# A change to a kernel

A Trainium2 kernel in raw Bass. Each change is traced through the code before it is run; then its result is given, and at the end why.

## The inputs

From the reference program:

~~~python
D_MODEL = 1024
BATCH = 1
SEQ = 128
DEPTH = 1
DEC_BATCH = 1
DEC_SEQ = 512
PAST_LEN = 128
GRID_W = 64
NA_HEADS = 8
NA_HEAD_DIM = 64
NA_WIDTH = NA_HEADS * NA_HEAD_DIM
NA_KH = 8
NA_KW = 16
NA_QB = 16
NA_KB = NA_QB + NA_KW
NA_SCALE = NA_HEAD_DIM ** -0.5
Q_BLOCK = 128
M_HEADS = 4
M_DK = 128
M_DV = 128
M_WIDTH = M_HEADS * M_DV
M_CHUNK = 128
M_SCALE = M_DK ** -0.5
M_F_BIAS_LO = 3.0
M_F_BIAS_HI = 6.0
CONV_WIDTH = 512
CONV_K = 3
D_FF = ((8 * D_MODEL // 3 + 255) // 256) * 256
N_BRANCH = 3
N_MOD = 6
EPS = 1e-6
NEG = -1e30
SPLITS = ([NA_WIDTH] * 3
          + [M_HEADS * M_DK, M_HEADS * M_DK, M_WIDTH, M_WIDTH, 2 * M_HEADS, 2 * M_HEADS]
          + [CONV_WIDTH] * 3
          + [N_BRANCH * D_MODEL])
D_IN = sum(SPLITS)
SPLIT_IDX = np.cumsum(SPLITS)[:-1].tolist()
kernel_name = 'hybrid_na_mlstm_conv_diffusion_step'
~~~

The reference program's inputs, by name, type and shape:

~~~text
x_prompt: float32 [1, 128, 1024]
x_sample: float32 [1, 512, 1024]
c: float32 [1, 1024]
cache_k: float32 [1, 1, 8, 128, 64]
cache_v: float32 [1, 1, 8, 128, 64]
state_C: float32 [1, 1, 2, 4, 128, 128]
state_n: float32 [1, 1, 2, 4, 128]
state_m: float32 [1, 1, 2, 4]
c_ctx: float32 [1024]
w_ada: float32 [1, 1024, 6144]
b_ada: float32 [1, 6144]
g_pre_mix: float32 [1, 1024]
g_post_mix: float32 [1, 1024]
g_pre_ffn: float32 [1, 1024]
g_post_ffn: float32 [1, 1024]
w_in: float32 [1, 1024, 8208]
b_gate: float32 [1, 3072]
m_b_i: float32 [1, 2, 4]
m_b_f: float32 [1, 2, 4]
na_rpb: float32 [1, 8, 15, 31]
m_norm_g: float32 [1, 512]
conv_w: float32 [1, 3, 512]
w_br_na: float32 [1, 512, 1024]
w_br_m: float32 [1, 512, 1024]
w_br_cv: float32 [1, 512, 1024]
w_out: float32 [1, 1024, 1024]
w_ffn_gate: float32 [1, 1024, 2816]
w_ffn_up: float32 [1, 1024, 2816]
w_ffn_down: float32 [1, 2816, 1024]
~~~

## The kernel

This version passes the check below. Parts that the changes do not touch are left out, as marked.

~~~python
import concourse.bass as bass
from concourse import mybir
from contextlib import ExitStack
F32 = mybir.dt.float32
F32R = mybir.dt.float32r
ALU = mybir.AluOpType
ACT = mybir.ActivationFunctionType
X = mybir.AxisListType.X
P = 128
D = 1024
KD = D // P
CTX, LAT = 128, 512
T = LAT + CTX
HT = T // 2
TT = T // P
EPS = 1e-6
HEADS, DH = 8, 64
GRID, ROWS = 64, LAT // 64
QB, KB, KW = 16, 32, 16
NQB = GRID // QB
KSTART = [min(max(j * QB - KW // 2, 0), GRID - KB) for j in range(NQB)]
SHIFT = [16 - (j * QB - KSTART[j]) for j in range(NQB)]
BTYPE = [0, 1, 1, 2]
NKEY = ROWS * KB + CTX
MH, DK = 4, 128
CH = LAT // P
RW = 36
FF = 2816
FK = FF // P
UW = 256
BIG = 1e30
ROOM = 212832
NA_SCALE = DH ** -0.5
M_SCALE = DK ** -0.5
C_NAQ, C_NAK, C_NAV, C_MQ, C_MK, C_MV, C_MO, C_MIF = 0, 512, 1024, 1536, 2048, 2560, 3072, 3584
C_CB, C_CC, C_CX, C_GATE = 3600, 4112, 4624, 5136
R_BADA, R_GPM, R_GPF, R_BG, R_MG, R_CW, R_C = 0, 48, 56, 64, 88, 92, 104
NROWS = 120
DOWN_TILES = [2] + [4] * ((FK - 2) // 4)
DOWN_FIRST = [sum(DOWN_TILES[:i]) for i in range(len(DOWN_TILES))]
# ... lines 41 to 76 left out
UNITS = weight_units()
BLOCKS_HELD = 4
FIRST_ADA = 8
def parts_of(n):
    kind, _, kc, w = UNITS[n]
    if n < FIRST_ADA:
        return 0
    return 1 if kind == "mif" else kc * w // 1024
BLOCKS = [(n, p) for n in range(len(UNITS)) for p in range(parts_of(n))]
BLOCK_OF = {np_: b for b, np_ in enumerate(BLOCKS)}
def block_shape(b):
    kind, _, kc, w = UNITS[BLOCKS[b][0]]
    if kind == "br":
        return 4, UW
    if kind in ("v", "mv", "out", "down"):
        return 2, 512
    return KD, P
UNIT_OF = {(k, w): n for n, (k, w, _, _) in enumerate(UNITS)}
NA_UNITS = ([("lat", hp, j) for hp in (0, 1) for j in range(NQB)] + [("ctx", 0, 0)]
            + [("lat", hp, j) for hp in (2, 3) for j in range(NQB)] + [("ctx", 1, 0)])
ML_UNITS = []
# ... lines 98 to 100 left out
for st in range(CH):
# ... lines 102 to 104 left out
def is_ada(b):
    return UNITS[BLOCKS[b][0]][0] == "ada"
def drain_engine(kind, what):
    return "V" if kind in ("cx", "cb", "br", "mif", "ada_col", "ada_pair", "fu", "kout", "out", "down") else "A"
FIRST_DOWN = ([0, 1], [2, 3, 4])
def make_plan():
    plan, groups = [], []
    def group(kind, unit, *what, bank=None):
        g = len(groups)
        groups.append(dict(kind=kind, unit=unit, what=what, eng=drain_engine(kind, what),
                           bank=g % 4 if bank is None else bank))
        plan.append(("group", g))
        return g
    def tiles(n):
        kind = UNITS[n][0]
        for f in range(2 if kind != "mif" else 1):
            for h in range(2):
                yield lambda f=f, h=h: group(kind, n, f, h)
    ahead = [0]
    def use(n, *parts):
        split_to(BLOCK_OF[n, parts[0]] + BLOCKS_HELD)
        for p in parts:
            plan.append(("use", BLOCK_OF[n, p]))
    def split_to(end):
        while ahead[0] < min(end, len(BLOCKS)):
            b = ahead[0]
            ahead[0] += 1
            plan.append(("split", b))
            if is_ada(b):
                while len(pending) >= 2:
                    group("ada_col", pending.pop(0))
                plan.append(("use", b))
                group("ada_row", BLOCKS[b][0])
                pending.append(BLOCKS[b][0])
# ... lines 139 to 167 left out
    def first_rows(i):
        group("ada_row", 2 * i, bank=4)
        group("ada_row", 2 * i + 1, bank=5)
        group("ada_pair", 2 * i + 1, bank=6)
# ... lines 172 to 190 left out
    while UNITS[n][0] != "out":
# ... lines 192 to 220 left out
        if kind == "k":
            if which == 0:
                N = len(NA_UNITS)
# ... lines 224 to 266 left out
    def ff_group(k, i, f, h):
        group(k, UNIT_OF[(k, i)], f, h, bank=(4 if k == "fu" else 0) + 2 * h + f)
# ... lines 269 to 313 left out
FF_FIRST, FF_ROUNDS = 2, FK // 2 - 4
FF_BODY = PLAN[_rounds[FF_FIRST - 1]:_rounds[FF_FIRST]]
PROGRAM = PLAN[:_rounds[FF_FIRST - 1]] + [("ff_loop",)] + PLAN[_rounds[FF_FIRST - 1 + FF_ROUNDS]:]
GROUPS_A_ROUND = 8
DRAINS_A_ROUND = 4
assert BLOCKS_HELD == 4
def drains(eng, g):
    return sum(1 for x in GROUPS[:g + 1] if x["eng"] == eng)
def last_user(bank, g):
    prev = [i for i in range(g) if GROUPS[i]["bank"] == bank]
    return prev[-1] if prev else None
# ... lines 325 to 340 left out
def hi_ready(b):
    return sum(1 for i in range(b + 1) if not is_ada(i))
# ... lines 343 to 364 left out
STORED = list(dict.fromkeys(origin(b) for b in range(len(BLOCKS))))
STORED_AT = {o: i for i, o in enumerate(STORED)}
ADA = [n for n, u in enumerate(UNITS) if u[0] == "ada"]
def ada_slot(n):
    return ADA.index(n) % 2
RELEASE = [release_of(b) for b in range(len(BLOCKS))]
LAST = {}
for _g, _x in enumerate(GROUPS):
    LAST[(_x["kind"], UNITS[_x["unit"]][1] if _x["kind"] not in ("kout",) else 0, _x["what"])] = _g
def gid(kind, which, *what):
    return LAST[(kind, which, what)]
def program(nc, a, out, vline):
    ctx = ExitStack()
    with ctx:
        base = (nc.sbuf_base + 31) // 32 * 32
        ctx.enter_context(nc.sbuf_tensor("whole", [P, ROOM // 4], F32))
        def at(name, shape, offset, dt=F32):
            size = 4
            for n in shape[1:]:
                size *= n
            assert offset + size <= ROOM, name
            return nc.alloc_sbuf_tensor_at(name, shape, dt, offset=base + offset)
        def chain(start, *items):
            got = []
            for name, shape, dt in items:
                got.append(at(name, shape, start, dt))
                size = 4
                for n in shape[1:]:
                    size *= n
                start += (size + 31) // 32 * 32
            return got, start
        (raw, w_hi, w_lo, h_hi, h_lo), R0 = chain(
            0, ("raw", [P, BLOCKS_HELD, 1024], F32), ("w_hi", [P, BLOCKS_HELD, 1024], F32R),
            ("w_lo", [P, BLOCKS_HELD, 1024], F32R),
            ("h_hi", [P, KD, T], F32R), ("h_lo", [P, KD, T], F32R))
        (cst, cols, mod, half_bg, cond, small, adarow, gbias, neghalf), R1 = chain(
            R0, ("cst", [P, 736], F32), ("cols", [P, NROWS], F32), ("mod", [P, 4, KD, 2], F32),
            ("half_bg", [P, 24], F32), ("cond", [P, KD, 32], F32),
            ("small", [P, 64], F32), ("adarow", [P, 2, UW], F32), ("gbias", [RW, 3], F32),
            ("neghalf", [P, 8], F32))
        ident = cst[:, 0:128]
        mask_m = cst[:, 128:384].rearrange("p (d t) -> p d t", d=2)
        mask_na = cst[:, 384:480].rearrange("p (y k) -> p y k", y=3)
        sel = cst[:, 480:736].rearrange("p (c m) -> p c m", c=2)
        (naq, nak, vtok, kct, bm, braw, sx, pt), _e = chain(
            R1, ("naq", [P, 4, T], F32), ("nak", [P, 4, T], F32), ("vtok", [P, 10, 512], F32),
            ("kct", [P, 4, CTX], F32), ("bm", [P, 3, 2, NKEY], F32),
            ("braw", [P, 2, 512], F32), ("sx", [P, 2, 2, NKEY], F32), ("pt", [P, 2, 2, NKEY], F32))
        MQ = ROOM - 10240 * 3 - 10336
        assert _e <= MQ, _e
        (mq, mk, mv, att), _ = chain(
            MQ, ("mq", [P, MH, T], F32), ("mk", [P, MH, T], F32), ("mv", [P, TT, MH, 129], F32),
            ("att", [P, 4, T], F32))
        vst = at("vst", [P, CH, 512], _e - 2 * 6144)
        xt = at("xt", [P, TT, D], R1)
        xnt = at("xnt", [P, KD, T], R1 + 20480)
        junk = at("junk", [P, D], R1 + 40960 + 2048)
        ada0 = at("ada0", [P, FIRST_ADA, KD * UW], ROOM - FIRST_ADA * KD * UW * 4)
        (bo_hi, bo_lo, cl, cout, hsum, mnat, mcols, dec, e_sb, st_sb, kw_sb, tmp_sb, num_sb, merged, gt), _e = chain(
            R1, ("bo_hi", [P, 4, T], F32R), ("bo_lo", [P, 4, T], F32R), ("cl", [P, 8, 129], F32),
            ("cout", [P, 2, 2, 129], F32), ("hsum", [P, TT, 512], F32), ("mnat", [RW, T], F32),
            ("mcols", [P, TT, 4, 8], F32), ("dec", [P, 8, CH], F32), ("e_sb", [P, 2, 2, P], F32),
            ("st_sb", [P, 2, 2, P], F32), ("kw_sb", [P, 2, 2, P], F32), ("tmp_sb", [P, 2, 129], F32),
            ("num_sb", [P, 2, 129], F32), ("merged", [P, KD, T], F32), ("gt", [P, 2, T], F32))
        assert _e <= MQ, (_e, MQ)
        MG = _e - 5120 - 20480
        cu = at("cu", [P, 2, T], MG)
        t1 = at("t1", [P, 2, T], MG + 5120)
        ib = at("ib", [RW, T], R1 + 20480 * 2 + 2048)
        lf = at("lf", [RW, T], R1 + 20480 * 2 + 2048 + 2560)
        st = [at(f"stat{i}", [RW, T], R1 + 2560 * i) for i in range(7)]
        mo = at("mo", [P, MH, T], MQ)
        hmt = at("hmt", [P, MH, T], MQ + 10240)
        g1 = at("g1", [P, 2, D], MQ + 20480)
        bb1 = at("bb1", [P, 2, D], MQ + 20480 + 10336)
        g2 = at("g2", [P, 2, D], R1 + 20480)
        bb2 = at("bb2", [P, 2, D], R1 + 20480 + 8192)
        x1 = at("x1", [P, TT, D], R1)
        (xb, xn, junk2), _e = chain(
            R1 + 20480 + 8192 + 27648, ("xb", [P, 2, D], F32), ("xn", [P, 2, D], F32), ("junk2", [P, D], F32))
        h32 = at("h32", [P, 2, KD, P], _e)
        (ff, sg, y2, yb, yb_junk), _e = chain(
            R1 + 20480 + 8192, ("ff", [P, FK, T], F32), ("sg", [P, 4, HT], F32),
            ("y2", [P, TT, 512], F32), ("yb", [P, 2, 512], F32), ("yb_junk", [P, 512], F32))
        assert _e <= ROOM
        ps = ctx.enter_context(nc.psum_tensor("ps", [P, 8, 512], F32))
        A = [ps[:, 4 + i, :] for i in range(4)]
        def sem(name):
            return ctx.enter_context(nc.semaphore(name))
        def sems(names):
            return [sem(n) for n in names.split()]
        const_in, cols_in, kc_in, gb_in = sems("const_in cols_in kc_in gb_in")
        ada_in = [sem(f"ada_in{i}") for i in range(FIRST_ADA)]
        x_in = [sem(f"x_in{t}") for t in range(TT)]
        raw_in = [sem(f"raw_in{i}") for i in range(BLOCKS_HELD)]
        vc_in, br0_in, br_in, state_in = sems("vc_in br0_in br_in state_in")
        v_out, v_in = sems("v_out v_in")
        bc1_in, bc2_in = sems("bc1_in bc2_in")
        xb_in = sems("xb_in0 xb_in1")
        hi_done, lo_done = sems("hi_done lo_done")
        gemm_done, part_done, first_done, act_drain, dve_drain = sems("gemm_done part_done first_done act_drain dve_drain")
        act_order, dve_order, pool_order = sems("act_order dve_order pool_order")
        cond_zero, cond_rd = sems("cond_zero cond_rd")
        x_sq, x_rstd, x_nrm, x_tr = sems("x_sq x_rstd x_nrm x_tr")
        xt_dve, xt_act = sems("xt_dve xt_act")
        mod_in, h_aff, h_hid, h_lod = sems("mod_in h_aff h_hid h_lod")
        bias_rd, bias_zero, mv_ones = sems("bias_rd bias_zero mv_ones")
        na_sc, na_add, na_max, na_exp, na_prob, na_tr, na_pt, na_pv, na_out = sems(
            "na_sc na_add na_max na_exp na_prob na_tr na_pt na_pv na_out")
        f_neg, f_exp, f_ln, s_exp_in, s_exp, nat_rd, ms_tr, ms_rd, m_fin = sems(
            "f_neg f_exp f_ln s_exp_in s_exp nat_rd ms_tr ms_rd m_fin")
        ml_a, ml_dm, ml_e, ml_kw, ml_st, ml_b, ml_tmp, ml_c, ml_h = sems(
            "ml_a ml_dm ml_e ml_kw ml_st ml_b ml_tmp ml_c ml_h")
        conv_rd, bo_hid, bo_lod, merged_add = sems("conv_rd bo_hid bo_lod merged_add")
        mo_rd, hm_sq, hm_rstd, hm_nrm, hm_tr, hm_out = sems("mo_rd hm_sq hm_rstd hm_nrm hm_tr hm_out")
        mg_hid, mg_lod, y0_sq, y_sq, y_rstd, x1_rd = sems("mg_hid mg_lod y0_sq y_sq y_rstd x1_rd")
        x1_sq, x1_rstd, xn_rd, n2_tr, n2_ev, n2_hid, n2_lod = sems("x1_sq x1_rstd xn_rd n2_tr n2_ev n2_hid n2_lod")
        ffs_hi, ffs_lo, z0_sq, z_sq, z_rstd, fin_rd = sems("ffs_hi ffs_lo z0_sq z_sq z_rstd fin_rd")
        stored, c_out = sem("stored"), sems("c_out0 c_out1")
        block = ctx.enter_context(nc.Block())
        def half(h):
            return slice(h * HT, (h + 1) * HT)
        def tok(t):
            return slice(t * P, (t + 1) * P)
        def wait_release(eng, b, rnd=0):
            kind, value = RELEASE[b]
            eng.wait_ge(dict(gemm=gemm_done, part=part_done, first=first_done)[kind], value + GROUPS_A_ROUND * rnd)
        def wait_lo(eng, b, rnd=0):
            eng.wait_ge(lo_done, hi_ready(b) + BLOCKS_HELD * rnd)
        def block_of(buf, b):
            kc, w = block_shape(b)
            return buf[:, b % BLOCKS_HELD, :].rearrange("p (k w) -> p k w", k=kc)
        def weight(buf, n, k, f=0):
            kind = UNITS[n][0]
            if kind == "br":
                return block_of(buf, BLOCK_OF[n, 0])[:, k, f * P:(f + 1) * P]
            if kind in ("v", "mv", "out", "down"):
                per = block_shape(BLOCK_OF[n, 0])[0]
                return block_of(buf, BLOCK_OF[n, k // per])[:, k % per, :]
            return block_of(buf, BLOCK_OF[n, f])[:, k, :]
        def source(b, rnd=0):
            i = STORED_AT[origin(b)]
            return a["w_blocks"][bass.ds(i + rnd * BLOCKS_HELD, 1), :, :].rearrange("b p w -> p (b w)")
        def row_to_all(name, c0):
            return bass.AP(a[name].tensor, c0, [[0, P], [1, D]])
        def load_bias(eng, landed, hp):
            eng.dma_start(braw[:, :, :], a["rpb"][hp]).then_inc(landed, 16)
        @block.sync
        def _(sp):
            sp.dma_start(cols[:, :], a["cols"]).then_inc(cols_in, 16)
            def load(b, rnd=0):
                if b >= BLOCKS_HELD and is_ada(b - BLOCKS_HELD):
                    wait_release(sp, b - BLOCKS_HELD)
                elif b >= BLOCKS_HELD:
                    wait_lo(sp, b - BLOCKS_HELD, rnd)
                sp.dma_start(raw[:, b % BLOCKS_HELD, :], source(b, rnd)).then_inc(raw_in[b % BLOCKS_HELD], 16)
            def load_x(t):
                if t >= 2:
                    sp.wait_ge(x1_rd, t - 1)
                src = a["x_sample"][0, tok(t), :] if t < CH else a["x_prompt"][0]
                sp.dma_start(xb[:, t % 2, :], src).then_inc(xb_in[t % 2], 16)
            for t in range(TT):
                src = a["x_sample"][0, tok(t), :] if t < CH else a["x_prompt"][0]
                sp.dma_start(xt[:, t, :], src).then_inc(x_in[t], 16)
                if t == 0:
                    sp.dma_start(cst[:, :], a["consts"]).then_inc(const_in, 16)
            for i in range(4):
                for j in (2 * i, 2 * i + 1):
# ... lines 533 to 535 left out
            for step in PROGRAM:
# ... lines 537 to 555 left out
                elif step[0] == "ml" and step[1] == 1 and ML_UNITS[step[2]][0] == CH:
# ... lines 557 to 559 left out
                    sp.dma_start(out["C"][0, 0, dr, 2 * hp:2 * hp + 2].rearrange("h d e -> d h e"),
                                 cout[:, n % 2, :, 0:128]).then_inc(c_out[n % 2], 16)
                    sp.dma_start(out["n"][0, 0, dr, 2 * hp:2 * hp + 2].rearrange("h d -> d h"),
                                 cout[:, n % 2, :, 128], allow_slow_non_contiguous=True).then_inc(c_out[n % 2], 16)
                elif step[0] == "xload":
                    sp.wait_ge(mg_lod, KD)
# ... lines 566 to 574 left out
            sp.wait_ge(m_fin, 1)
            sp.dma_start(out["m"][0, 0, 0, :].rearrange("(h o) -> h o", o=1), small[0:4, 40:41]).then_inc(stored, 16)
            sp.dma_start(out["m"][0, 0, 1, :].rearrange("(h o) -> h o", o=1), small[32:36, 40:41]).then_inc(stored, 16)
            for s in c_out:
                sp.wait_ge(s, 64)
            sp.wait_ge(stored, 16 * (2 + TT + 2))
        @block.gpsimd
        def _(pool):
            seen = [0]
            def link(ins):
                seen[0] += 1
                ins.then_inc(pool_order, 1)
                pool.wait_ge(pool_order, seen[0])
            def rstd(dst, src, width, n):
                link(nc.gpsimd.tensor_scalar(dst, src, 1.0 / n, EPS, ALU.mult, ALU.add))
                return nc.gpsimd.tensor_tensor(dst, dst, neghalf[:, 0:width], ALU.pow)
            link(nc.gpsimd.memset(neghalf[:, :], -0.5))
            nc.gpsimd.memset(cond[:, :, :], 0.0).then_inc(cond_zero, 1)
            pool.dma_start(gbias[:, :], a["gbias"]).then_inc(gb_in, 16)
            for t in range(TT):
                pool.wait_ge(x_sq, t + 1)
                rstd(small[:, 8 + t:9 + t], small[:, t:t + 1], 1, D).then_inc(x_rstd, 1)
            def bias(hp):
                if hp == 0:
# ... lines 599 to 613 left out
            for step in PROGRAM:
# ... lines 615 to 623 left out
                elif step[0] == "vout":
                    for t in range(CH):
                        pool.wait_ge(act_drain, drains("A", gid("v", 0, t)))
                        pool.dma_start(vline[tok(t), :], vst[:, t, :]).then_inc(v_out, 16)
                    pool.wait_ge(v_out, 16 * CH)
                    for j in range(NQB):
# ... lines 630 to 680 left out
        def _(act):
            seen = [0]
            def link(ins):
                seen[0] += 1
                ins.then_inc(act_order, 1)
                act.wait_ge(act_order, seen[0])
            def split_hi(b, rnd=0):
                s = b % BLOCKS_HELD
                act.wait_ge(raw_in[s], 16 * (b // BLOCKS_HELD + 1) + 16 * rnd)
                if b >= BLOCKS_HELD:
                    wait_release(act, b - BLOCKS_HELD, rnd)
                ins = nc.scalar.activation(w_hi[:, s, :], raw[:, s, :], ACT.Copy)
                ins.then_inc(hi_done, 1)
            def branch_hi(src, last_group, ready, k0):
                act.wait_ge(gemm_done, last_group + 1)
                act.wait_ge(*ready)
                for k in range(4):
                    nc.scalar.activation(bo_hi[:, k, :], src[:, k, :], ACT.Copy).then_inc(bo_hid, 1)
            def first_ff_hi(t):
                act.wait_ge(gemm_done, gid("fu", FK // 2 - 1, 1, 0 if t in FIRST_DOWN[0] else 1) + 1)
                act.wait_ge(dve_drain, drains("V", gid("fu", 0, 1, 1)))
                n = DOWN_TILES[0]
                nc.scalar.activation(h_hi[:, 0:n, tok(t)], ff[:, 0:n, tok(t)], ACT.Copy).then_inc(ffs_hi, 1)
            def ff_hi(o):
                kc, k0 = DOWN_TILES[o % 6], DOWN_FIRST[o % 6]
                if o < 2:
                    act.wait_ge(gemm_done, gid("fu", FK // 2 - 1, 1, 1) + 1)
                else:
                    wait_release(act, BLOCK_OF[UNIT_OF[("down", divmod(o - 2, 6))], 0])
                act.wait_ge(dve_drain, drains("V", gid("fu", FK // 2 - 1, 1, 1)))
                o2 = 4 * (o % 2)
                for k, n in ((0, kc // 2), (kc // 2, kc - kc // 2)):
                    nc.scalar.activation(h_hi[:, o2 + k:o2 + k + n, :], ff[:, k0 + k:k0 + k + n, :],
                                         ACT.Copy).then_inc(ffs_hi, 1)
            def drain(g, rnd=0):
                x = GROUPS[g]
# ... lines 717 to 733 left out
                elif kind == "v":
                    t, = x["what"]
                    act.wait_ge(gemm_done, g + 1)
                    dst = vst[:, t, :] if t < CH else vtok[:, 8, :]
                    nc.scalar.activation(dst, ps[:, x["bank"], :], ACT.Copy).then_inc(act_drain, 1)
                elif kind in ("mq", "k", "mk"):
                    dst, sc = dict(mq=(mq, M_SCALE), k=(nak, 1.0), mk=(mk, 1.0))[kind]
                    f, h = x["what"]
                    act.wait_ge(gemm_done, g + 1)
                    nc.scalar.activation(dst[:, 2 * which + f, half(h)], bank, ACT.Copy, scale=sc).then_inc(act_drain, 1)
                elif kind == "mv":
                    t, = x["what"]
                    act.wait_ge(gemm_done, g + 1)
                    nc.scalar.activation(mv[:, t, :, 0:128], ps[:, x["bank"], :].rearrange("p (h d) -> p h d", h=MH),
                                         ACT.Copy).then_inc(act_drain, 1)
                elif kind == "cc":
                    f, h = x["what"]
                    act.wait_ge(gemm_done, g + 1)
                    act.wait_ge(conv_rd, 2 * which)
                    nc.scalar.activation(cu[:, f, half(h)], bank, ACT.Copy).then_inc(act_drain, 1)
                elif kind == "cb":
                    f, h = x["what"]
                    if h == 1:
                        act.wait_ge(dve_drain, drains("V", g))
                        act.wait_ge(ms_rd, 3)
                        nc.scalar.activation(bo_hi[:, 2 * which + f, :], t1[:, f, :], ACT.Copy).then_inc(bo_hid, 1)
                elif kind == "gate":
                    f, h = x["what"]
# ... lines 762 to 767 left out
                    nc.scalar.activation(gt[:, f, half(h)], bank, ACT.Tanh, scale=0.5,
                                         bias=half_bg[:, t:t + 1]).then_inc(act_drain, 1)
                elif kind == "mo":
                    f, h = x["what"]
# ... lines 772 to 774 left out
                elif kind == "ada_row":
                    act.wait_ge(gemm_done, g + 1)
                    nc.scalar.activation(adarow[:, ada_slot(n), 0:UNITS[n][3]], ps[:, x["bank"], 0:UNITS[n][3]],
                                         ACT.Copy).then_inc(act_drain, 1)
                elif kind == "fg":
                    f, h = x["what"]
# ... lines 781 to 799 left out
            for step in PROGRAM:
# ... lines 801 to 810 left out
                elif step[0] == "xsq":
                    t = step[1]
                    act.wait_ge(x_in[t], 16)
                    nc.scalar.activation(junk[:, :], xt[:, t, :], ACT.Square,
                                         accum_out=small[:, t:t + 1]).then_inc(x_sq, 1)
                    act.wait_ge(x_sq, t + 1)
                elif step[0] == "xturn":
                    t = step[1]
                    act.wait_ge(x_tr, 2 * t + 1)
                    nc.scalar.activation(xnt[:, 0:4, tok(t)], ps[:, 2 * (t % 2), :].rearrange("p (k c) -> p k c", k=4),
                                         ACT.Copy).then_inc(xt_act, 1)
                elif step[0] == "down_unit":
                    if step[1] < 11:
# ... lines 824 to 832 left out
                elif step[0] == "hsplit":
                    for k in (2 * step[1], 2 * step[1] + 1):
                        act.wait_ge(h_aff, k + 1)
                        nc.scalar.activation(h_hi[:, k, :], xnt[:, k, :], ACT.Copy).then_inc(h_hid, 1)
                elif step[0] == "na":
                    _, sub, s = step
                    if sub == 0 and s < len(NA_UNITS):
# ... lines 840 to 842 left out
                        m = 2 if lat else 4
                        w = NKEY if lat else CTX
                        for i in range(m):
                            v = sx[:, b, i, :] if lat else sx[:, b, i // 2, (i % 2) * CTX:(i % 2 + 1) * CTX]
                            ins = nc.scalar.activation(v, v, ACT.Exp, bias=small[:, 16 + i:17 + i],
                                                       accum_out=small[:, 20 + i:21 + i])
                        ins.then_inc(na_exp, 1)
                        act.wait_ge(na_exp, s + 1)
                    if sub == 1 and 0 <= s - 1 < len(NA_UNITS):
                        n = s - 1
                        w = NKEY if NA_UNITS[n][0] == "lat" else 2 * CTX
                        act.wait_ge(na_tr, n + 1)
                        if n >= 2:
                            act.wait_ge(na_pv, n - 1)
                        nc.scalar.activation(pt[:, n % 2, :, 0:w], ps[:, 6:8, 0:w], ACT.Copy).then_inc(na_pt, 1)
                elif step[0] == "mstat":
                    act.wait_ge(f_neg, 1)
                    nc.scalar.activation(st[1][:, :], st[0][:, :], ACT.Exp).then_inc(f_exp, 1)
                    act.wait_ge(f_exp, 1)
                    nc.scalar.activation(st[2][:, :], st[1][:, :], ACT.Ln, bias=1.0).then_inc(f_ln, 1)
                elif step[0] == "mexp":
                    act.wait_ge(s_exp_in, 1)
                    for i in (4, 5, 2):
                        ins = nc.scalar.activation(st[i][:, :], st[i][:, :], ACT.Exp)
                    ins.then_inc(s_exp, 1)
                elif step[0] == "ml":
                    _, sub, n = step
                    ch, dr, hp, first, last = ML_UNITS[n]
                    b = n % 2
                    if sub == 0:
                        act.wait_ge(ml_a, n + 1)
                        if n == 0:
                            act.wait_ge(ms_rd, 3)
                        for i in range(2):
                            r = dr * 4 + 2 * hp + i
                            ins = nc.scalar.activation(kw_sb[:, b, i, :], A[2][:, i * P:(i + 1) * P], ACT.Copy,
                                                       scale=mcols[:, ch, 2, r:r + 1])
                        ins.then_inc(ml_kw, 1)
                        act.wait_ge(ml_dm, n + 1)
                        nc.scalar.activation(e_sb[:, b], e_sb[:, b], ACT.Exp, scale=-1.0).then_inc(ml_e, 1)
                    elif ch < CH:
                        act.wait_ge(ml_b, n + 1)
                        for i in range(2):
# ... lines 886 to 889 left out
                elif step[0] == "out_split":
# ... lines 891 to 893 left out
                    for k in range(k0, k1):
                        nc.scalar.activation(h_hi[:, k, :], merged[:, k, :], ACT.Copy, scale=0.5).then_inc(mg_hid, 1)
                elif step[0] == "down_start":
                    first_ff_hi(step[1])
                elif step[0] == "square2":
                    t = step[1]
                    act.wait_ge(x1_rd, t + 1)
                    nc.scalar.activation(junk2[:, :], x1[:, t, :], ACT.Square,
                                         accum_out=small[:, 8 + t:9 + t]).then_inc(x1_sq, 1)
                    act.wait_ge(x1_sq, t + 1)
                elif step[0] == "scale2":
# ... lines 905 to 908 left out
                    nc.scalar.activation(xn[:, t % 2, :], x1[:, t, :], ACT.Copy,
                                         scale=small[:, 8 + t:9 + t]).then_inc(xn_rd, 1)
                elif step[0] == "split2":
                    t = step[1]
                    for hh in range(2):
                        act.wait_ge(n2_ev, 2 * t + hh + 1)
                        nc.scalar.activation(h_hi[:, 4 * hh:4 * hh + 4, tok(t)], h32[:, t % 2, 4 * hh:4 * hh + 4],
                                             ACT.Copy).then_inc(n2_hid, 1)
        @block.vector
        def _(dve):
            seen = [0]
            def link(ins):
                seen[0] += 1
                ins.then_inc(dve_order, 1)
                dve.wait_ge(dve_order, seen[0])
            def split_low(b, rnd=0):
                dve.wait_ge(hi_done, hi_ready(b) + BLOCKS_HELD * rnd)
                s = b % BLOCKS_HELD
                nc.vector.tensor_tensor(w_lo[:, s, :], raw[:, s, :], w_hi[:, s, :].bitcast(F32),
                                        ALU.subtract).then_inc(lo_done, 1)
            def branch_lo(src, k0):
                for k in range(4):
                    dve.wait_ge(bo_hid, k0 + k + 1)
                    nc.vector.tensor_tensor(bo_lo[:, k, :], src[:, k, :], bo_hi[:, k, :].bitcast(F32),
                                            ALU.subtract).then_inc(bo_lod, 1)
            def ff_lo(o):
                kc, k0 = DOWN_TILES[o % 6], DOWN_FIRST[o % 6]
                o2 = 4 * (o % 2)
                for i, (k, n) in enumerate(((0, kc // 2), (kc // 2, kc - kc // 2))):
                    dve.wait_ge(ffs_hi, TT + 2 * o - 1 + i)
                    nc.vector.tensor_tensor(h_lo[:, o2 + k:o2 + k + n, :], ff[:, k0 + k:k0 + k + n, :],
                                            h_hi[:, o2 + k:o2 + k + n, :].bitcast(F32), ALU.subtract).then_inc(ffs_lo, 1)
            def drain(g, rnd=0):
                x = GROUPS[g]
# ... lines 943 to 971 left out
                elif kind == "cb":
# ... lines 973 to 976 left out
                    if h == 1:
                        k = 2 * which + f
                        dve.wait_ge(bo_hid, k + 1)
                        nc.vector.tensor_tensor(bo_lo[:, k, :], t1[:, f, :], bo_hi[:, k, :].bitcast(F32),
                                                ALU.subtract).then_inc(bo_lod, 1)
                elif kind == "br":
                    f, h = x["what"]
# ... lines 984 to 993 left out
                elif kind == "ada_pair":
# ... lines 995 to 997 left out
                    nc.vector.tensor_tensor(v, full[:, 0:8].rearrange("p (m k c) -> p m k c", m=2, k=2),
                                            bc.unsqueeze(3).to_broadcast([P, 2, 2, 2]), ALU.add).then_inc(dve_drain, 1)
                    dve.wait_ge(dve_drain, drains("V", g))
                    v = mod[:, 0, 2 * i:2 * i + 2, :]
# ... lines 1002 to 1004 left out
                elif kind == "ada_col":
                    m, i = which
                    if m in (2, 5):
# ... lines 1008 to 1014 left out
                        nc.vector.tensor_tensor(v, full[:, 0:2 * P].rearrange("p (c w) -> p c w", c=2),
                                                bb[:, 0:1, cc].to_broadcast([P, 2, P]), ALU.add).then_inc(dve_drain, 1)
                        dve.wait_ge(dve_drain, drains("V", g))
                        link(nc.vector.tensor_tensor(v, v, bb[:, 1:2, cc].to_broadcast([P, 2, P]), ALU.mult))
                    else:
                        v = mod[:, 2 if m == 4 else 3, i, :]
                        bc = cols[:, R_BADA + 8 * m + i:R_BADA + 8 * m + i + 1]
                        nc.vector.tensor_tensor(v, full[:, 0:2], bc.to_broadcast([P, 2]), ALU.add).then_inc(dve_drain, 1)
                        dve.wait_ge(dve_drain, drains("V", g))
                        if m == 4:
# ... lines 1025 to 1037 left out
            for step in PROGRAM:
# ... lines 1039 to 1082 left out
                elif step[0] == "hsplit":
                    for k in (2 * step[1], 2 * step[1] + 1):
                        dve.wait_ge(h_hid, k + 1)
                        nc.vector.tensor_tensor(h_lo[:, k, :], xnt[:, k, :], h_hi[:, k, :].bitcast(F32),
                                                ALU.subtract).then_inc(h_lod, 1)
                elif step[0] == "na":
                    _, sub, s = step
                    if sub == 0:
# ... lines 1091 to 1102 left out
                        if s < len(NA_UNITS):
# ... lines 1104 to 1110 left out
                            if kind == "lat":
# ... lines 1112 to 1116 left out
                                dve.wait_ge(na_add, s + 1)
                                nc.vector.tensor_reduce(small[:, 16:18], sx[:, b], X, ALU.max, negate=True).then_inc(na_max, 1)
                            else:
                                v = sx[:, b, :, 0:256]
                                nc.vector.tensor_copy(v, ps[:, 4:6, 0:256]).then_inc(na_add, 1)
                                dve.wait_ge(na_add, s + 1)
                                nc.vector.tensor_reduce(small[:, 16:20].rearrange("p (a i) -> p a i", a=2),
                                                        v.rearrange("p a (i k) -> p a i k", i=2), X, ALU.max,
                                                        negate=True).then_inc(na_max, 1)
                    if sub == 1 and s < len(NA_UNITS):
                        kind, hp, j = NA_UNITS[s]
# ... lines 1128 to 1136 left out
                elif step[0] == "conv":
# ... lines 1138 to 1143 left out
                    u, y = cu[:, f, :], t1[:, f, :]
                    link(nc.vector.tensor_scalar(y, u, w[1], None, ALU.mult))
                    pieces = []
                    for lo, hi in ((0, LAT), (LAT, T)):
                        pieces += [(lo + 1, hi, -1, w[0]), (lo, hi - 1, 1, w[2])]
                    for j, (lo, hi, d, wk) in enumerate(pieces):
                        ins = nc.vector.scalar_tensor_tensor(y[:, lo:hi], u[:, lo + d:hi + d], wk, y[:, lo:hi],
                                                             ALU.mult, ALU.add)
                        if j < 3:
                            link(ins)
                    ins.then_inc(conv_rd, 1)
                elif step[0] == "mstat":
                    dve.wait_ge(dve_drain, drains("V", gid("mif", 0, 0, 1)))
                    nc.vector.scalar_tensor_tensor(st[0][:, :], lf[:, :], -1.0, lf[:, :], ALU.mult,
                                                   ALU.min).then_inc(f_neg, 1)
                    dve.wait_ge(f_ln, 1)
                    link(nc.vector.scalar_tensor_tensor(lf[:, :], lf[:, :], 0.0, st[2][:, :], ALU.min, ALU.subtract))
                    spans = ((0, LAT), (LAT, T))
                    def turned(dst, src):
                        nc.vector.tensor_copy(dst[0:32, :], src[0:32, :])
                        for lo, hi in spans:
                            ins = nc.vector.tensor_copy(dst[32:RW, lo:hi], src[32:RW, lo:hi][:, ::-1])
                        return ins
                    link(turned(st[0], ib))
                    link(turned(st[1], lf))
                    ones, zero, m0 = st[6], small[0:RW, 42:43], gbias[:, 2:3]
                    link(nc.vector.memset(ones[:, :], 1.0))
                    link(nc.vector.memset(zero, 0.0))
                    for c in range(TT):
                        ins = nc.vector.tensor_tensor_scan(st[2][:, tok(c)], ones[:, tok(c)], st[1][:, tok(c)], 0.0,
                                                           ALU.mult, ALU.add)
                    link(ins)
                    link(nc.vector.tensor_tensor(st[0][:, :], st[0][:, :], st[2][:, :], ALU.subtract))
                    mcur = m0
                    for c in range(TT):
                        if c == CH:
                            mcur = zero
                        end = (c + 1) * P
                        link(nc.vector.tensor_tensor_scan(st[3][:, tok(c)], st[0][:, tok(c)], st[0][:, tok(c)], mcur,
                                                          ALU.max, ALU.max))
                        nc.vector.tensor_scalar(st[4][:, tok(c)], st[3][:, tok(c)], -1.0, mcur, ALU.mult, ALU.add)
                        nc.vector.tensor_scalar(st[5][:, tok(c)], st[0][:, tok(c)], st[3][:, end - 1:end], None,
                                                ALU.subtract)
                        nxt = small[0:RW, 57 + c:58 + c] if c < CH else small[0:RW, 40:41]
                        ins = nc.vector.tensor_tensor(nxt, st[2][:, end - 1:end], st[3][:, end - 1:end], ALU.add)
                        if c == CH:
                            ins.then_inc(m_fin, 1)
                            dve.wait_ge(m_fin, 1)
                        else:
                            link(ins)
                        mcur = nxt
                    nc.vector.scalar_tensor_tensor(st[2][:, :], st[2][:, :], -1.0, st[3][:, :], ALU.mult,
                                                   ALU.subtract).then_inc(s_exp_in, 1)
                    dve.wait_ge(s_exp_in, 1)
                    dve.wait_ge(stored, 32)
                    turned(ib, st[0])
                    link(turned(mnat, st[3]))
                    dve.wait_ge(s_exp, 1)
                    turned(lf, st[4])
                    turned(st[1], st[5])
                    turned(st[6], st[2]).then_inc(nat_rd, 1)
                elif step[0] == "mcols":
                    for i, c0, c1 in ((0, 0, 3), (1, 3, TT)):
                        dve.wait_ge(ms_tr, c1)
                        src = A[i][:, 0:(c1 - c0) * 4 * RW].rearrange("p (c q r) -> p c q r", q=4, r=RW)
                        nc.vector.tensor_copy(mcols[:, c0:c1, :, 0:4], src[:, :, :, 0:4])
                        nc.vector.tensor_copy(mcols[:, c0:c1, :, 4:8], src[:, :, :, 32:36]).then_inc(ms_rd, 1)
                    dve.wait_ge(ms_tr, TT + 1)
                    nc.vector.tensor_copy(dec[:, :, :], A[2][:, 0:32].rearrange("p (r c) -> p r c", r=8)).then_inc(ms_rd, 1)
                    dve.wait_ge(ms_rd, 3)
                    dve.wait_ge(state_in, 16)
                elif step[0] == "ml":
                    _, sub, n = step
                    ch, dr, hp, first, last = ML_UNITS[n]
                    b = n % 2
                    if sub == 0:
                        dve.wait_ge(ml_a, n + 1)
                        for i in range(2):
                            r = dr * 4 + 2 * hp + i
                            ins = nc.vector.scalar_tensor_tensor(e_sb[:, b, i, :], A[0][:, i * P:(i + 1) * P],
                                                                 mcols[:, ch, 0, r:r + 1], mask_m[:, dr, :],
                                                                 ALU.subtract, ALU.max)
                        ins.then_inc(ml_dm, 1)
                        dve.wait_ge(ml_e, n + 1)
# ... lines 1228 to 1266 left out
                elif step[0] == "hm":
# ... lines 1268 to 1274 left out
                    elif sub == 1:
                        dve.wait_ge(hm_rstd, c + 1)
                        y = hsum[:, c, :].rearrange("p (h d) -> p h d", h=MH)
                        nc.vector.tensor_tensor(y, y, v.unsqueeze(2).to_broadcast([P, MH, 128]), ALU.mult).then_inc(hm_nrm, 1)
                    else:
                        dve.wait_ge(hm_tr, c + 1)
# ... lines 1281 to 1286 left out
                elif step[0] == "out_split":
                    for k in range(step[1], step[2]):
                        dve.wait_ge(mg_hid, k + 1)
                        nc.vector.scalar_tensor_tensor(h_lo[:, k, :], merged[:, k, :], 0.5,
                                                       h_hi[:, k, :].bitcast(F32), ALU.mult,
                                                       ALU.subtract).then_inc(mg_lod, 1)
                elif step[0] == "down_start":
                    t = step[1]
                    dve.wait_ge(ffs_hi, t + 1)
                    n = DOWN_TILES[0]
                    nc.vector.tensor_tensor(h_lo[:, 0:n, tok(t)], ff[:, 0:n, tok(t)],
                                            h_hi[:, 0:n, tok(t)].bitcast(F32), ALU.subtract).then_inc(ffs_lo, 1)
                elif step[0] == "resid":
                    t = step[1]
# ... lines 1301 to 1319 left out
                elif step[0] == "split2":
                    t = step[1]
                    for hh in range(2):
                        kk = slice(4 * hh, 4 * hh + 4)
                        dve.wait_ge(n2_hid, 2 * t + hh + 1)
                        nc.vector.tensor_tensor(h_lo[:, kk, tok(t)], h32[:, t % 2, kk], h_hi[:, kk, tok(t)].bitcast(F32),
                                                ALU.subtract).then_inc(n2_lod, 1)
                elif step[0] == "final":
                    t = step[1]
# ... lines 1329 to 1336 left out
        def _(pe):
            def bank_free(g, rnd=0):
                prev = last_user(GROUPS[g]["bank"], g)
                if prev is not None:
                    e = GROUPS[prev]["eng"]
                    pe.wait_ge(act_drain if e == "A" else dve_drain, drains(e, prev) + DRAINS_A_ROUND * rnd)
            def three(dst, wh, wl, xh, xl, first, last):
                nc.tensor.matmul(dst, wh, xh, start=first, stop=False)
                nc.tensor.matmul(dst, wh, xl, start=False, stop=False)
                return nc.tensor.matmul(dst, wl, xh, start=False, stop=last)
            def block_ready(b, rnd=0):
                if is_ada(b):
                    pe.wait_ge(raw_in[b % BLOCKS_HELD], 16 * (b // BLOCKS_HELD + 1))
                    return
                pe.wait_ge(hi_done, hi_ready(b) + BLOCKS_HELD * rnd)
                wait_lo(pe, b, rnd)
# ... lines 1353 to 1425 left out
            def mv_part(t, j):
                n = UNIT_OF[("mv", 0)]
                g = gid("mv", 0, t)
                if j == 0:
                    bank_free(g)
                for k in (2 * j, 2 * j + 1):
                    ins = three(ps[:, GROUPS[g]["bank"], :], h_hi[:, k, tok(t)], h_lo[:, k, tok(t)],
                                weight(w_hi, n, k), weight(w_lo, n, k), k == 0, k == KD - 1)
                return ins
# ... lines 1435 to 1460 left out
            for step in PROGRAM:
# ... lines 1462 to 1490 left out
                elif step[0] == "na":
# ... lines 1492 to 1537 left out
                    if sub == 1 and 0 <= s - 1 < len(NA_UNITS):
# ... lines 1539 to 1544 left out
                        for i in range(2):
                            for c in range(3 if kind == "lat" else 2):
                                ins = nc.tensor.transpose(A[2 + i][:, c * P:(c + 1) * P],
                                                          sx[:, n % 2, i, c * P:(c + 1) * P], ident)
                        ins.then_inc(na_tr, 1)
                elif step[0] == "mcols":
                    pe.wait_ge(nat_rd, 1)
                    for c in range(TT):
                        for q, src in enumerate((ib, lf, st[1], st[6])):
                            col = (4 * (c % 3) + q) * RW
                            ins = nc.tensor.transpose(A[c // 3][:, col:col + RW], src[:, tok(c)],
                                                      ident[0:RW, 0:RW])
                        ins.then_inc(ms_tr, 1)
                    for dr in range(2):
                        for hd in range(MH):
                            r = dr * 4 + hd
                            sr = dr * 32 + hd
                            e0 = P - 1 if dr == 0 else 0
                            ins = nc.tensor.matmul(A[2][:, r * CH:(r + 1) * CH],
                                                   ident[0:RW, sr:sr + 1].to_broadcast([RW, P]),
                                                   lf[:, e0:e0 + (CH - 1) * P + 1:P], start=True, stop=True)
                    ins.then_inc(ms_tr, 1)
                elif step[0] == "ml":
                    _, sub, n = step
                    ch, dr, hp, first, last = ML_UNITS[n]
                    b = n % 2
                    if sub == 0:
                        pe.wait_ge(ms_rd, 3)
                        if n:
                            pe.wait_ge(ml_c, n)
                        for i in range(2):
                            hd = 2 * hp + i
                            sr = dr * 32 + hd
                            pr = slice(i * P, (i + 1) * P)
                            nc.tensor.matmul(A[0][:, pr], ident[0:RW, sr:sr + 1].to_broadcast([RW, P]),
                                             mnat[:, tok(ch)], start=True, stop=True)
                            nc.tensor.matmul(A[1][:, pr], mk[:, hd, tok(ch)], mq[:, hd, tok(ch)], start=True, stop=True)
                            ins = nc.tensor.transpose(A[2][:, pr], mk[:, hd, tok(ch)], ident)
                        ins.then_inc(ml_a, 1)
                    else:
                        pe.wait_ge(ml_st, n + 1)
                        pe.wait_ge(ml_kw, n + 1)
                        if n == 0:
                            pe.wait_ge(mv_ones, 1)
                            pe.wait_ge(act_drain, drains("A", gid("mv", 0, TT - 1)))
                        for i in range(2):
                            hd = 2 * hp + i
                            r = dr * 4 + hd
                            pr = slice(i * 129, (i + 1) * 129)
                            ins = nc.tensor.matmul(A[3][:, pr], st_sb[:, b, i, :], mv[:, ch, hd, :], start=True, stop=True)
                            if ch < CH:
                                ins = nc.tensor.matmul(A[0][:, pr], mq[:, hd, tok(ch)], cl[:, r, :], start=True, stop=True)
                            if ch == CH or not last:
                                ins = nc.tensor.matmul(A[1][:, pr], kw_sb[:, b, i, :], mv[:, ch, hd, :], start=True, stop=True)
                        ins.then_inc(ml_b, 1)
                elif step[0] == "hm" and step[1] == 2:
# ... lines 1601 to 1631 left out
        lo = np.clip(q - KW // 2, 0, GRID - KW)
# ... lines 1633 to 1637 left out
_PLAIN = ["x_prompt", "x_sample", "b_ada", "g_post_mix", "g_post_ffn"]
_OUTS = dict(yp=(1, CTX, D), ys=(1, LAT, D), k=(1, 1, HEADS, CTX, DH), v=(1, 1, HEADS, CTX, DH),
             C=(1, 1, 2, MH, DK, 128), n=(1, 1, 2, MH, DK), m=(1, 1, 2, MH))
def kernel(**inputs):
# ... lines 1642 to 1685 left out
    a = {n: nc.dram_tensor("in_" + n, v.shape, F32, kind="ExternalInput").ap() for n, v in given.items()}
    vline = nc.dram_tensor("vline", (LAT, 512), F32).ap()
    out = {n: nc.dram_tensor("out_" + n, shape, F32, kind="ExternalOutput").ap() for n, shape in _OUTS.items()}
# ... lines 1689 to 1692 left out
~~~

## The check

Each version is built for the chip and then run in the instruction-level simulator with its race detector on. The run must end, and the outputs must be finite and agree with the reference within bounds. A version can fail by a data race, a semaphore race, a deadlock, NaN or inf, wrong values, a read of memory that it has not written, or a refusal by the build. The simulator fills memory that was never written with NaN and refuses most reads of bytes that still belong to an earlier tile.

## Change 1, to the kernel above

~~~diff
--- before.py
+++ after.py
@@ -397,11 +397,11 @@
             0, ("raw", [P, BLOCKS_HELD, 1024], F32), ("w_hi", [P, BLOCKS_HELD, 1024], F32R),
             ("w_lo", [P, BLOCKS_HELD, 1024], F32R),
             ("h_hi", [P, KD, T], F32R), ("h_lo", [P, KD, T], F32R))
-        (cst, cols, mod, half_bg, cond, small, adarow, gbias, neghalf), R1 = chain(
+        (cst, cols, mod, half_bg, cond, small, adarow, gbias, neghalf, selr), R1 = chain(
             R0, ("cst", [P, 736], F32), ("cols", [P, NROWS], F32), ("mod", [P, 4, KD, 2], F32),
             ("half_bg", [P, 24], F32), ("cond", [P, KD, 32], F32),
             ("small", [P, 64], F32), ("adarow", [P, 2, UW], F32), ("gbias", [RW, 3], F32),
-            ("neghalf", [P, 8], F32))
+            ("neghalf", [P, 8], F32), ("selr", [P, RW], F32R))
         ident = cst[:, 0:128]
         mask_m = cst[:, 128:384].rearrange("p (d t) -> p d t", d=2)
         mask_na = cst[:, 384:480].rearrange("p (y k) -> p y k", y=3)
@@ -422,7 +422,7 @@
         ada0 = at("ada0", [P, FIRST_ADA, KD * UW], ROOM - FIRST_ADA * KD * UW * 4)
         (bo_hi, bo_lo, cl, cout, hsum, mnat, mcols, dec, e_sb, st_sb, kw_sb, tmp_sb, num_sb, merged, gt), _e = chain(
             R1, ("bo_hi", [P, 4, T], F32R), ("bo_lo", [P, 4, T], F32R), ("cl", [P, 8, 129], F32),
-            ("cout", [P, 2, 2, 129], F32), ("hsum", [P, TT, 512], F32), ("mnat", [RW, T], F32),
+            ("cout", [P, 2, 2, 129], F32), ("hsum", [P, TT, 512], F32), ("mnat", [P, T], F32R),
             ("mcols", [P, TT, 4, 8], F32), ("dec", [P, 8, CH], F32), ("e_sb", [P, 2, 2, P], F32),
             ("st_sb", [P, 2, 2, P], F32), ("kw_sb", [P, 2, 2, P], F32), ("tmp_sb", [P, 2, 129], F32),
             ("num_sb", [P, 2, 129], F32), ("merged", [P, KD, T], F32), ("gt", [P, 2, T], F32))
@@ -473,6 +473,7 @@
             "na_sc na_add na_max na_exp na_prob na_tr na_pt na_pv na_out")
         f_neg, f_exp, f_ln, s_exp_in, s_exp, nat_rd, ms_tr, ms_rd, m_fin = sems(
             "f_neg f_exp f_ln s_exp_in s_exp nat_rd ms_tr ms_rd m_fin")
+        sel_rd = sem("sel_rd")
         ml_a, ml_dm, ml_e, ml_kw, ml_st, ml_b, ml_tmp, ml_c, ml_h = sems(
             "ml_a ml_dm ml_e ml_kw ml_st ml_b ml_tmp ml_c ml_h")
         conv_rd, bo_hid, bo_lod, merged_add = sems("conv_rd bo_hid bo_lod merged_add")
@@ -858,6 +859,9 @@
                 elif step[0] == "mstat":
                     act.wait_ge(f_neg, 1)
                     nc.scalar.activation(st[1][:, :], st[0][:, :], ACT.Exp).then_inc(f_exp, 1)
+                    for q in (0, 64):
+                        ins = nc.scalar.activation(selr[q:q + 64, :], ident[q:q + 64, q:q + RW], ACT.Copy)
+                    ins.then_inc(sel_rd, 1)
                     act.wait_ge(f_exp, 1)
                     nc.scalar.activation(st[2][:, :], st[1][:, :], ACT.Ln, bias=1.0).then_inc(f_ln, 1)
                 elif step[0] == "mexp":
@@ -1196,8 +1200,14 @@
                                                    ALU.subtract).then_inc(s_exp_in, 1)
                     dve.wait_ge(s_exp_in, 1)
                     dve.wait_ge(stored, 32)
-                    turned(ib, st[0])
+                    nc.vector.memset(mnat[:, :].bitcast(F32), 0.0)
+                    link(turned(ib, st[0]))
                     link(turned(mnat, st[3]))
+                    nc.vector.tensor_tensor(mnat[64:96, :], st[3][0:32, :], mnat[0:32, :].bitcast(F32), ALU.subtract)
+                    for lo, hi in spans:
+                        ins = nc.vector.tensor_tensor(mnat[96:64 + RW, lo:hi], st[3][32:RW, lo:hi][:, ::-1],
+                                                      mnat[32:RW, lo:hi].bitcast(F32), ALU.subtract)
+                    link(ins)
                     dve.wait_ge(s_exp, 1)
                     turned(lf, st[4])
                     turned(st[1], st[5])
@@ -1570,14 +1580,16 @@
                     b = n % 2
                     if sub == 0:
                         pe.wait_ge(ms_rd, 3)
+                        if n == 0:
+                            pe.wait_ge(sel_rd, 1)
                         if n:
                             pe.wait_ge(ml_c, n)
                         for i in range(2):
                             hd = 2 * hp + i
                             sr = dr * 32 + hd
                             pr = slice(i * P, (i + 1) * P)
-                            nc.tensor.matmul(A[0][:, pr], ident[0:RW, sr:sr + 1].to_broadcast([RW, P]),
-                                             mnat[:, tok(ch)], start=True, stop=True)
+                            nc.tensor.matmul(A[0][:, pr], selr[:, sr:sr + 1].to_broadcast([P, P]), mnat[:, tok(ch)],
+                                             start=True, stop=True)
                             nc.tensor.matmul(A[1][:, pr], mk[:, hd, tok(ch)], mq[:, hd, tok(ch)], start=True, stop=True)
                             ins = nc.tensor.transpose(A[2][:, pr], mk[:, hd, tok(ch)], ident)
                         ins.then_inc(ml_a, 1)
~~~

### Trace

1. Hunks in order.
- First `chain`: adds `selr` [P, 36] F32R; `R1` moves up.
- Second `chain`: `mnat` goes from [36, 640] F32 to [128, 640] F32R.
- New semaphore `sel_rd`.
- ScalarE "mstat": two Copy activations write `selr[0:64]` and `selr[64:128]` from `ident`, and the second increments `sel_rd`.
- VectorE "mstat": a `memset` of `mnat` viewed as F32; `turned(ib, st[0])` becomes linked; three new `tensor_tensor` write `mnat[64:96]` and `mnat[96:100]`.
- TensorE "ml" sub 0: waits for `sel_rd` at n = 0; the matmul into `A[0]` (bank 4) takes `selr` broadcast to [128, 128] and all 128 partitions of `mnat`.

2. Space. `selr` is 36·4 = 144 bytes, rounded to 160, so `R1` grows by 160. `mnat` stays at 640·4 = 2560 bytes a partition.
- R0: 3·16384 + 2·20480 = 90112.
- Old R1: 2944 + 480 + 256 + 96 + 1024 + 256 + 2048 + 32 + 32 = 7168, giving 97280. New R1 = 97440.
- MQ = 212832 − 30720 − 10336 = 171776, so 74336 bytes lie between R1 and MQ.
- Attention chain: 10240 + 10240 + 20480 + 2048 + 9216 + 4096 + 6144 + 6144 = 68608. It fits.
- mLSTM chain: 10240·2 + 4128 + 2080 + 10240 + 2560 + 640 + 128 + 3·2048 + 1056·2 + 20480 + 5120 = 74112. 74112 ≤ 74336, with 224 bytes spare.
- FF chain: 97440 + 28672 = 126112; plus 56320 + 5120 + 10240 + 4096 + 2048 = 77824 gives 203936 ≤ 212832.
- `h32`: 97440 + 56320 + 20480 + 8192 = 182432, inside ROOM.

3. Do fixed and moving regions now overlap? `ada0` starts at 212832 − 65536 = 147296; `junk` ends at R1 + 47104 = 144544, below it. `xb` to `h32` cover 153760 to 182432, and `g1` starts at MQ + 20480 = 192256. `g2` and `bb2` end at R1 + 36864. The overlap of `junk2`/`h32` with `mo`/`hmt` (from 171776) keeps the same pairs except that `junk2` ends at 174240 instead of 174080, still inside `mo`. No new pair appears.

4. What else lives under `mnat`? Its offset is R1 + 20480 + 4128 + 2080 + 10240 = R1 + 36928, up to R1 + 39488. Under the attention layout that is `vtok` (R1 + 20480 to 40960), slots 8 and 9: slot 8 starts at 20480 + 16384 = 36864. The old write touched partitions 0 to 35 there; the new one touches all 128. The readers of `vtok` that contract over keys read those bytes on many partitions, and the old write already had to follow them. The `memset` stands behind `dve.wait_ge(s_exp_in, 1)` and `dve.wait_ge(stored, 32)`, the same two waits that guarded the old first write; the second looks like the wait for the two context K/V stores, of which V leaves from `vtok[:, 8, :]`. The store lines are left out. `st` ends at R1 + 17920 and `ib` starts at R1 + 43008, so neither meets `mnat`.

5. Is the write after the `memset` ordered? The `memset` has no increment, but `link(turned(ib, st[0]))` increments on the last later VectorE instruction and waits on it. The VectorE queue is strict FIFO, and the wait follows completion of that later instruction, so the copies into `mnat` come after. `link(turned(mnat, st[3]))` then closes the read-after-write for the subtractions, which read `mnat[0:36]`. The three subtractions write disjoint regions: [64:96] all columns, [96:100] columns 0:512 and 512:640. `link(ins)` ends them before `nat_rd`.

6. Operands of the subtractions. First: `st[3][0:32]` and `mnat[0:32]` both start at partition 0; output at 64, 32 partitions. Others: both inputs start at partition 32, output at 96, 4 partitions. The Trainium skill, "VectorE: DVE Perf Modes", states that the compiler refuses a `tensor_tensor` whose SBUF inputs start on different partitions and that a hang needs inputs in different quadrants; here both inputs agree, so neither applies. The outputs start on quadrant boundaries.

7. `selr`. q = 0: `selr[0:64, c] = ident[p, c]`, a one at p = c for c < 36. q = 64: `selr[64:128, c] = ident[p, 64 + c]`, columns 64:100, a one at p = 64 + c. All 128 × 36 values are written. `ident` arrived under `const_in`; ScalarE has by then consumed results of TensorE transposes that read `ident`, through `x_tr`, so the load precedes. The neighbours are the Exp on `st[1]` and the Ln behind `f_exp`; the copies touch neither `st` buffer. `sel_rd` goes to 1 once and is waited once with 1.

8. Values. For dr = 0, hp = 0, i = 0: sr = 0, and the matmul sums `mnat[0]` + `mnat[64]`. For dr = 1, hp = 1, i = 1: sr = 35, summing `mnat[35]` + `mnat[99]`, with row 99 = reversed `st[3][35]` minus its rounded copy. High plus low restores m. Rows 36:64 and 100:128 hold 0.0 from the `memset`, so no NaN meets a zero weight. Rows 4:32 come from `st[3]`, which the old matmul also contracted. TensorE reads `mnat` after `ms_rd` ≥ 3, which follows `nat_rd` and hence all new writes. No wrong value or race is found.

9. Legality of the matmul. Both operands are F32R, K = 128, M = 128, N = 128, output over all 128 partitions of one bank. The Trainium skill, "PSUM — Partial Sum Buffer", notes that float32r matmuls force the full column group, which agrees with this output. `start=True` clears bits only, so the i = 0 half keeps its data. The stationary operand has a zero step along its columns; the old F32 matmul had the same form, but whether float32r accepts it the Trainium skill does not say.

10. Producer dtype. Every F32R matmul operand in the passing code is written under the F32R name (`w_hi`, `w_lo`, `h_hi`, `h_lo`, `bo_hi`, `bo_lo`), and `.bitcast(F32)` is used only on reads. The new `nc.vector.memset(mnat[:, :].bitcast(F32), 0.0)` is the first printed write of an F32 view into bytes that an F32R matmul consumes: rows 36:64 and 100:128 have no other writer. The `tensor_copy` into `mnat` with an F32R output and a reversed source is also new. Whether the build accepts an F32-typed producer for a float32r operand the Trainium skill does not say. Zero is exact in either format, so numerically nothing is lost; the question stays open only as a build rule.

11. Weighing. Space fits with 224 bytes spare, every semaphore count closes, and the arithmetic reproduces the old row broadcast. No printed line shows a certain fault. The riskiest access is the `memset` over all partitions of the `vtok` bytes, closed by `dve.wait_ge(stored, 32)` and, towards the following copies, by `link(turned(ib, st[0]))`. The remaining danger is a build refusal over the float32r forms of steps 9 and 10, which rests on builder behaviour not stated anywhere here. The forecast is a pass, with refusal as the leading alternative.

Verdict before the run: it passes the check (chance of passing: 57 in 100).

### Result

The version passed the check. It also gave the right result on a Trainium2 chip.

## Why change 1 passed

A near version failed with a data race:

~~~text
RaceCondition: Single-core race (core 0)
WRITE(mnat_86) without proper synchronization with prior op READ(vtok_66) that updates stored to 32, but this WRITE only waited on stored >= 0. The prior op is SDMA packets on HWDGE queue of SP (qSPDynamicHW) engines 0,1,2,3,4,5,6,7,8,9,10,11,12,13,14,15 (#50 on engine 0).
Prior Instruction I-206 :  SP DMACopy out=[dt.float32@out_v_set:[[64, 128], [8192, 8], [1, 64]]] in=[dt.float32@vtok_66_set+4096:[[5120, 128], [64, 8], [1, 64]]] queue=qSPDynamicHW mode=Copy oob_is_err=True cce_op=AluOpType.bypass single_packet=False ant_dge_precooked=True  update:S[stored]+=16
[cut]
~~~

From that version to this one:

~~~diff
--- before.py
+++ after.py
@@ -1171,5 +1171,4 @@
                     link(turned(st[0], ib))
                     link(turned(st[1], lf))
-                    nc.vector.memset(mnat[:, :].bitcast(F32), 0.0)
                     ones, zero, m0 = st[6], small[0:RW, 42:43], gbias[:, 2:3]
                     link(nc.vector.memset(ones[:, :], 1.0))
@@ -1202,5 +1201,6 @@
                     dve.wait_ge(s_exp_in, 1)
                     dve.wait_ge(stored, 32)
-                    turned(ib, st[0])
+                    nc.vector.memset(mnat[:, :].bitcast(F32), 0.0)
+                    link(turned(ib, st[0]))
                     link(turned(mnat, st[3]))
                     nc.vector.tensor_tensor(mnat[64:96, :], st[3][0:32, :], mnat[0:32, :].bitcast(F32), ALU.subtract)
~~~

The most fragile place is `nc.vector.memset(mnat[:, :].bitcast(F32), 0.0)`, which writes bytes that `vtok` held. `mnat` covers R1 + 36928 to R1 + 39488. `vtok` starts at R1 + 20480, and slot 8 covers R1 + 36864 to R1 + 38912.

The message names a reader of those bytes: the DMA `I-206` into `out_v_set`, which reads `vtok_66_set+4096`, that is 8 · 512 elements in, slot 8, on all 128 partitions, and updates `stored` to 32. In the near version the `memset` stood after `link(turned(st[1], lf))`, ahead of `dve.wait_ge(stored, 32)`, so it "only waited on stored >= 0". This version puts it directly behind that wait, the wait that also guarded the original first write, `turned(mnat, st[3])`.

The rule comes from the message and from the Trainium skill, "DMA: Bandwidth & Descriptors": a DMA runs on up to 16 engines that finish independently, and only its full increment of 16 marks it as done. Here the `memset`, a write to its source, is ordered by waiting for that count. On a chip the early `memset` could zero part of the context V before it is stored (not run).

With the `memset` moved next to the copies into `mnat`, `link(turned(ib, st[0]))` supplies the semaphore wait between them.

The trace in hindsight. Step 4 decided it: it placed `mnat` over `vtok` slots 8 and 9 and the `memset` behind `dve.wait_ge(stored, 32)`. It guessed, from left-out lines, that this wait covers the store from `vtok[:, 8, :]`; the message confirms it for that store, while the other 16 as the K store remains a guess. Step 7 took the order of `ident` after `const_in` from left-out TensorE lines. The doubts of steps 9 and 10 are settled: the build accepted the broadcast float32r stationary operand, the F32 view in the `memset` and the reversed copy into F32R, and the chip gave the right result.

To carry over. When a change adds an initialising write to an SBUF buffer that aliases an earlier one, compute the byte overlap and place the write behind the wait that covers the last reader of those bytes, outgoing DMAs included, at the DMA's full semaphore count.
